# A change to a kernel

A Trainium2 kernel in Tile. Each change is traced through the code before it is run; then its result is given, and at the end why.

## The inputs

From the reference program:

~~~python
D_MODEL = 2048
BATCH = 1
SEQ = 256
DEPTH = 1
RET_HEADS = 4
RET_DV = D_MODEL // RET_HEADS
RET_DK = RET_DV // 2
RET_CHUNK = 256
RET_THETA = 10000.0
ATT_HEAD_DIM = 64
ATT_HEADS = D_MODEL // ATT_HEAD_DIM
ATT_KV_HEADS = ATT_HEADS // 8
WINDOW = 128
ATT_BLOCK = WINDOW
ROPE_THETA = 500000.0
ROPE_DIM = ATT_HEAD_DIM // 4
D_FF = ((-(-8 * D_MODEL // 3) + 255) // 256) * 256
DEEPNORM_ALPHA = (2.0 * DEPTH) ** 0.25
DEEPNORM_BETA = (8.0 * DEPTH) ** -0.25
LN_EPS = 1e-5
GN_EPS = 1e-5
kernel_name = 'hybrid_retention_swa_sink_deepnorm'
_drawn_inputs = setup_inputs
def setup_inputs(seed: int = 0) -> dict:
    key = jax.random.key(seed)
    ks = jax.random.split(key, 16)
    f32 = jnp.float32
    x = jax.random.normal(ks[0], (BATCH, SEQ, D_MODEL), f32)
    start = jax.random.randint(ks[1], (BATCH, 1), 0, 1024, dtype=jnp.int32)
    positions = start + jnp.arange(SEQ, dtype=jnp.int32)[None, :]
    sizes = _in_proj_sizes()
    scales = _in_proj_scales()
    seg_keys = jax.random.split(ks[2], len(sizes))
    w_in = jnp.concatenate(
        [jax.random.normal(sk, (DEPTH, D_MODEL, sz), f32) * (D_MODEL ** -0.5 * sc)
         for sk, sz, sc in zip(seg_keys, sizes, scales)], axis=-1)
    ret_gn_g = 1.0 + 0.02 * jax.random.normal(ks[3], (DEPTH, RET_HEADS * RET_DV), f32)
    ret_gn_b = 0.02 * jax.random.normal(ks[4], (DEPTH, RET_HEADS * RET_DV), f32)
    att_sinks = 0.5 * jax.random.normal(ks[5], (DEPTH, ATT_HEADS), f32)
    w_out = jax.random.normal(ks[6], (DEPTH, D_MODEL, D_MODEL), f32) * (D_MODEL ** -0.5 * DEEPNORM_BETA)
    ln1_g = 1.0 + 0.02 * jax.random.normal(ks[7], (DEPTH, D_MODEL), f32)
    ln1_b = 0.02 * jax.random.normal(ks[8], (DEPTH, D_MODEL), f32)
    w_gate = jax.random.normal(ks[9], (DEPTH, D_MODEL, D_FF), f32) * (D_MODEL ** -0.5 * DEEPNORM_BETA)
    w_up = jax.random.normal(ks[10], (DEPTH, D_MODEL, D_FF), f32) * (D_MODEL ** -0.5 * DEEPNORM_BETA)
    w_down = jax.random.normal(ks[11], (DEPTH, D_FF, D_MODEL), f32) * (D_FF ** -0.5 * DEEPNORM_BETA)
    ln2_g = 1.0 + 0.02 * jax.random.normal(ks[12], (DEPTH, D_MODEL), f32)
    ln2_b = 0.02 * jax.random.normal(ks[13], (DEPTH, D_MODEL), f32)
    return {'x': x, 'positions': positions, 'w_in': w_in, 'ret_gn_g': ret_gn_g,
            'ret_gn_b': ret_gn_b, 'att_sinks': att_sinks, 'w_out': w_out,
            'ln1_g': ln1_g, 'ln1_b': ln1_b, 'w_gate': w_gate, 'w_up': w_up,
            'w_down': w_down, 'ln2_g': ln2_g, 'ln2_b': ln2_b}
def setup_inputs(seed=0):
    import zlib
    import numpy as np
    out = dict(_drawn_inputs(seed))
    spreads = {}
    factors = {'ret_gn_g': 28.672,
     'ret_gn_b': 27.774,
     'att_sinks': 60.668,
     'ln1_g': 7.593,
     'ln1_b': 7.7,
     'ln2_g': 8.407,
     'ln2_b': 8.045}
    for name, (base, spread) in spreads.items():
        noise = np.random.default_rng([zlib.crc32(name.encode()), seed]).standard_normal(out[name].shape)
        drawn = base * np.exp(spread * noise) if base else spread * noise
        out[name] = jnp.asarray(drawn.astype(out[name].dtype))
    for name, factor in factors.items():
        out[name] = (out[name] * factor).astype(out[name].dtype)
    return out
~~~

## The kernel

This version passes the check below. Parts that the changes do not touch are left out, as marked.

~~~python
import math
from contextlib import ExitStack
import numpy as np
import concourse.bass as bass
import concourse.tile as tile
from concourse import mybir
F32 = mybir.dt.float32
F32R = mybir.dt.float32r
I32 = mybir.dt.int32
AF = mybir.ActivationFunctionType
ALU = mybir.AluOpType
RIGHT = "right"
P = 128
SEQ = 256
DM = 2048
DFF = 5632
C = 512
KT = DM // P
KB = 4
KS = 4
HD = 64
NSPL = 3
NSPL0 = 3
NWARM = 3
TD = 14
CP = 1
NQ = 3
NX = 2
PG = 4
NGEN = 3
PC = 2
NH = 32
NKV = 4
RH = 4
ALPHA = 2.0 ** 0.25
EPS = 1e-5
NEG = -3.0e38
TWO_PI = 2.0 * math.pi
PI_LO = 3.1415925
FREQ_HEX = (
# ... lines 41 to 53 left out
NFR = 136
LINE = 64
NFL = 160
XT = 2
def _split_const(v, grid, parts):
    out = []
    for i in range(parts - 1):
        g = 2.0 ** grid[i]
        q = round(v / g) * g
        out.append(q)
        v -= q
    out.append(v)
    return out
INV2PI = 1.0 / TWO_PI
def _frac_scaled(e):
    from fractions import Fraction
    pi = Fraction(31415926535897932384626433832795028841971693993751, 10 ** 49)
    v = Fraction(2) ** e / (2 * pi)
    return v - round(v)
def _digits(e, g1, g2):
    v = _frac_scaled(e)
    s = 2.0 ** e
    out = []
    for g in (g1, g2):
        from fractions import Fraction
        q = Fraction(2) ** g
        d = round(v / q) * q
        out.append(float(d) / s)
        v -= d
    out.append(float(v) / s)
    return out
def layer_kernel(ctx, tc, a, out):
    nc = tc.nc
    PS = bass.MemoryType.PSUM
    const = ctx.enter_context(tc.tile_pool(name="const", bufs=1))
    edge = ctx.enter_context(tc.tile_pool(name="edge", bufs=1, side=RIGHT))
    edge.tile([P, 24], F32, name="edge")
    rawp = ctx.enter_context(tc.tile_pool(name="raw", bufs=3))
    spl = ctx.enter_context(tc.tile_pool(name="spl", bufs=NSPL))
    psc = ctx.enter_context(ExitStack())
    psp = {}
    def banks(*kinds):
        psc.close()
        psp.clear()
        for nm, nb in kinds:
            psp[nm] = psc.enter_context(tc.tile_pool(name=nm, bufs=nb, space=PS, reuse_waits="tile"))
    SPLIT = (("acc", 4), ("tr", 2), ("mx", 2))
    banks(*SPLIT)
    def bank(kind, shape):
        if "all" in psp:
            return psp["all"].tile(shape, F32, name="bank")
        return psp[kind].tile(shape, F32, name=kind)
    small = ctx.enter_context(tc.tile_pool(name="small", bufs=4))
    bg = []
    class Job:
        def __init__(self, gen, deps=()):
            self.gen, self.deps, self.over, self.hold = gen, list(deps), False, False
            bg.append(self)
        def ready(self):
            return all(d.over for d in self.deps)
        def step(self):
            try:
                self.hold = bool(next(self.gen))
            except StopIteration:
                self.over, self.hold = True, False
                bg.remove(self)
    def pump(n):
        for _ in range(n):
            for j in [j for j in bg if j.ready()][:NGEN]:
                j.step()
    def drain():
        while bg:
            pump(1)
    def settle():
        while any(j.hold for j in bg):
            for j in [j for j in bg if j.hold]:
                j.step()
    class Chunk:
        def __init__(self, src, nk, lhs, done, sizes=None, order=None, wide=False):
            self.wide = wide
            self.src, self.nk, self.lhs, self.done = src, nk, lhs, done
            sizes = sizes or [KB] * (nk // KB)
            self.blocks = []
            self.steps = []
            k = 0
            for n in sizes:
                self.blocks.append((k, n))
                for i in range(0, n, KS):
                    m = min(KS, n - i)
                    self.steps.append((k + i, m, len(self.blocks) - 1, i))
                k += n
            ns = len(self.steps)
            self.order = order(ns) if order else [(i, (0, 1)) for i in range(ns)]
            self.raw = {}
            self.hl = {}
            self.uses = {}
            self.left = [nk, nk]
            for i, ts in self.order:
                self.uses[i] = self.uses.get(i, 0) + 1
            self.acc = [None, None]
        def extra(self, i):
            return self.wide and i % 4 in (1, 3)
        def slot(self, i):
            if self.extra(i):
                return "spx", XT
            return ("spl", NSPL) if self.src is not None else ("spl0", NSPL0)
        def dma(self, b):
            k, n = self.blocks[b]
            if self.src is None:
                x_dma(b)
                self.raw[b] = xraw[b][:, :, SEQ:]
                return
            r = rawp.tile([P, KB, C], F32, name="raw")
            if n == KB:
                nc.sync.dma_start(out=r, in_=self.src[k // KB])
            else:
                o = k % KB
                nc.sync.dma_start(out=r[:, 0:n], in_=self.src[k // KB][:, o:o + n])
            self.raw[b] = r
        def cast(self, i):
            k, m, b, o = self.steps[i]
            r = self.raw[b][:, o:o + m]
            if self.src is None:
                h = ini.tile([P, max(XS), C], F32R, name="wh1", bufs=NSPL0)
                l = ini.tile([P, max(XS), C], F32R, name="wl1", bufs=NSPL0)
            elif self.extra(i):
                h = sc["spx"].tile([P, KS, C], F32R, name="wh2")
                l = sc["spx"].tile([P, KS, C], F32R, name="wl2")
            else:
                h = spl.tile([P, KS, C], F32R, name="wh")
                l = spl.tile([P, KS, C], F32R, name="wl")
            nc.scalar.copy(out=h[:, 0:m], in_=r)
            nc.vector.tensor_sub(out=l[:, 0:m], in0=r, in1=h[:, 0:m].bitcast(F32))
            self.hl[i] = (h, l)
        def mm(self, i, ts):
            k0, m, _, _ = self.steps[i]
            wh, wl = self.hl[i]
            for j in range(m):
                k = k0 + j
                for t in ts:
                    if self.acc[t] is None:
                        self.acc[t] = bank("acc", [P, C])
                    st = self.left[t] == self.nk
                    self.left[t] -= 1
                    sp = self.left[t] == 0
                    xh, xl = self.lhs(k, t)
                    nc.tensor.matmul(self.acc[t], lhsT=xh, rhs=wh[:, j], start=st, stop=False)
                    nc.tensor.matmul(self.acc[t], lhsT=xh, rhs=wl[:, j], start=False, stop=False)
                    nc.tensor.matmul(self.acc[t], lhsT=xl, rhs=wh[:, j], start=False, stop=sp)
            self.uses[i] -= 1
            if not self.uses[i]:
                del self.hl[i]
                return 1
            return 0
        def finish(self, ts):
            for t in ts:
                if self.left[t] == 0:
                    self.done(self, t)
    class PairChunk:
        FORM = {"R": (("P1", "A11", 0), ("C11", "A12", 1), ("C12", "S4", 2)),
                "T": (("P5", "S1", 0), ("P7", "S3", 1), ("P6", "S2", 2), ("C21", "A22", 3))}
        def __init__(self, src, seq, lhs, lhs_s, mid, done, quiet=False):
            self.quiet = quiet
            self.src, self.blocks, self.lhs, self.lhs_s, self.mid, self.done = src, seq, lhs, lhs_s, mid, done
            self.steps = []
            self.need = {}
            for b, (kind, kp) in enumerate(seq):
                for u in ("RT" if kind == "S" else "s"):
                    self.steps.append((u, kp, b))
                    for p, _ in self.parts(u, kp):
                        self.need[p] = self.need.get(p, 0) + 1
            self.order = [(i, (0, 1)) for i in range(len(self.steps))]
            self.left = dict(self.need)
            self.raw = {}
            self.hl = {}
            self.acc = {}
            self.at = 0
            self.last_s = max([i for i, st in enumerate(self.steps) if st[0] == "T"], default=-1)
        def parts(self, u, kp):
            if u == "s":
                out_ = []
                for j, (kk, c) in enumerate(((0, 1), (0, 0), (1, 0), (1, 1))):
                    for t in range(2):
                        out_.append((f"C{t + 1}{c + 1}", (j, 2 * kp + kk, t)))
                return out_
            return [(p, (j, x)) for p, x, j in self.FORM[u]]
        def slot(self, i):
            return ("sp2", 1) if self.steps[i][0] == "T" else ("spl", NSPL)
        def dma(self, b):
            r = rawp.tile([P, KB, C], F32, name="raw")
            nc.sync.dma_start(out=r, in_=self.src[self.blocks[b][1]])
            self.raw[b] = r
        def cast(self, i):
            u, kp, b = self.steps[i]
            r = self.raw[b]
            if u == "R":
                x = sc["tp"].tile([P, 4, C], F32, name="tsum")
# ... lines 251 to 254 left out
            if u == "T":
                h = sc["sp2"].tile([P, KS, C], F32R, name="th")
                l = sc["sp2"].tile([P, KS, C], F32R, name="tl")
                r, h_, l_ = self.tsum, h, l
            else:
                h = spl.tile([P, KS, C], F32R, name="wh")
                l = spl.tile([P, KS, C], F32R, name="wl")
                h_, l_ = h, l
                if u == "R":
                    r, h_, l_ = r[:, 1:4], h[:, 0:3], l[:, 0:3]
            nc.scalar.copy(out=h_, in_=r)
            nc.vector.tensor_sub(out=l_, in0=r, in1=h_.bitcast(F32))
            self.hl[i] = (h, l)
        def mm(self, i, ts):
            u, kp, b = self.steps[i]
            wh, wl = self.hl.pop(i)
            for p, arg in self.parts(u, kp):
                j = arg[0]
                if u == "s":
                    xh, xl = self.lhs(arg[1], arg[2])
                elif arg[1][0] == "A":
                    xh, xl = self.lhs(2 * kp + int(arg[1][2]) - 1, int(arg[1][1]) - 1)
                else:
                    xh, xl = self.lhs_s(kp, int(arg[1][1]) - 1)
                if p not in self.acc:
                    self.acc[p] = bank("acc", [P, C])
                st = self.left[p] == self.need[p]
                self.left[p] -= 1
                sp = self.left[p] == 0
                nc.tensor.matmul(self.acc[p], lhsT=xh, rhs=wh[:, j], start=st, stop=False)
                nc.tensor.matmul(self.acc[p], lhsT=xh, rhs=wl[:, j], start=False, stop=False)
                nc.tensor.matmul(self.acc[p], lhsT=xl, rhs=wh[:, j], start=False, stop=sp)
            self.at = i
            return 1
        def finish(self, ts):
            if self.at == self.last_s:
                self.mid(self)
            if self.at == len(self.steps) - 1:
                self.done(self)
    LOOK_B = 3
    XB = 4
    class Stream:
        def __init__(self):
            self.steps = []
            self.casts = []
            self.blocks = []
            self.si = self.ci = self.bi = 0
            self.live = {}
            self.precast = {}
        def add(self, ch):
            nb = len(self.blocks)
            self.blocks += [(ch, b) for b in range(len(ch.blocks))]
            self.casts += [(ch, i, nb + st[2]) for i, st in enumerate(ch.steps)]
            self.steps += [(ch, i, ts) for i, ts in ch.order]
        def ahead(self):
            while True:
                cb = self.casts[min(self.ci, len(self.casts) - 1)][2]
                while self.bi < min(len(self.blocks), cb + LOOK_B):
                    ch, b = self.blocks[self.bi]
                    ch.dma(b)
                    self.bi += 1
                if self.ci >= len(self.casts):
                    return
                ch, i, _ = self.casts[self.ci]
                nm, cap = ch.slot(i)
                if self.live.get(nm, 0) >= cap:
                    return
                if self.ci in self.precast:
                    self.precast.pop(self.ci)()
                ch.cast(i)
                self.ci += 1
                self.live[nm] = self.live.get(nm, 0) + 1
        def run(self, upto, pieces):
            while self.si < upto:
                self.ahead()
                ch, i, ts = self.steps[self.si]
                self.live[ch.slot(i)[0]] -= ch.mm(i, ts)
                self.si += 1
                ch.finish(ts)
                if not getattr(ch, "quiet", False):
                    pump(pieces)
                elif ch.last_s <= ch.at < len(ch.steps) - 2:
                    pump(PG)
                elif ch.at == len(ch.steps) - 2:
                    settle()
    stream = Stream()
    jobs = {}
    NC0 = P + NFR
    cst = const.tile([P, LINE * -(-NC0 // LINE)], F32, name="cst")
    ident = cst[:, 0:P]
    freq = cst[:, P:NC0]
    halfpi = const.tile([P, LINE], F32, name="halfpi")[:, 0:1]
    nc.gpsimd.memset(halfpi, math.pi / 2)
    def bcast_cols(dram, c0, n):
        return dram[0:1, c0:c0 + n].broadcast_to([P, n])
    def split_evict(dst_h, dst_l, src):
        nc.scalar.copy(out=dst_h, in_=src)
        nc.vector.tensor_sub(out=dst_l, in0=src, in1=dst_h.bitcast(F32))
    def rsqrt(dst, var):
        t = small.tile([P, 1], F32, name="rs")
        nc.vector.tensor_scalar(out=t, in0=var, scalar1=EPS, scalar2=None, op0=ALU.add)
        nc.vector.reciprocal(out=t, in_=t)
        nc.scalar.activation(out=dst, in_=t, func=AF.Sqrt)
    inp = ExitStack()
    xp = inp.enter_context(tc.tile_pool(name="xp", bufs=1))
    xh = xp.tile([P, KT, SEQ], F32R, name="xh")
    xl = xp.tile([P, KT, SEQ], F32R, name="xl")
    att = xp.tile([P, 2, DM], F32, name="att")
    st_all = xp.tile([P, RH, 384], F32, name="st_all")
    xsc = ExitStack()
    xa = xsc.enter_context(tc.tile_pool(name="xa", bufs=1))
    msk = xa.tile([P, RH * 384 + 256], F32, name="msk")
    dmask = msk[:, 0:RH * 384].rearrange("p (h c) -> p h c", h=RH)
    bmask = msk[:, RH * 384:]
    sinks = xa.tile([P, LINE], F32, name="sinks")[:, 0:NH]
    cosr = xa.tile([P, 2, NFL], F32, name="cosr")[:, :, 0:NFR]
    sinr = xa.tile([P, 2, NFL], F32, name="sinr")[:, :, 0:NFR]
    sinn = xa.tile([P, 2, NFL], F32, name="sinn")[:, :, 0:NFR]
    kT = xa.tile([P, NKV, SEQ], F32, name="kT")
    kvt = xa.tile([P, 2, C], F32, name="kvt")
    isc = ExitStack()
    ini = isc.enter_context(tc.tile_pool(name="ini", bufs=1))
    warm = ini.tile([P, P + C], F32, name="warm")
    nc.gpsimd.memset(warm, 0.0)
    nc.scalar.copy(out=halfpi, in_=halfpi)
# ... lines 380 to 384 left out
    XS = [1, 1, 2, 2, 2, 2, 2, 2, 2]
    xraw = {}
    def x_dma(b):
        k = sum(XS[:b])
        r = ini.tile([P, max(XS), SEQ + C], F32, name="xraw", bufs=XB)
        nc.sync.dma_start(out=r[:, 0:XS[b]], in_=a["xw"][:, k:k + XS[b]])
        xraw[b] = r
        if b == 2:
            nc.scalar.dma_start(out=cst[:, 0:NC0], in_=a["consts"][:, 0:NC0])
            xraw["pos"] = xa.tile([P, LINE], I32, name="posi")[:, 0:2]
            nc.scalar.dma_start(out=xraw["pos"], in_=a["pos"])
    def x_cast(b):
        k = sum(XS[:b])
        ks = slice(k, k + XS[b])
        r = xraw[b][:, 0:XS[b], 0:SEQ]
        nc.scalar.copy(out=xh[:, ks], in_=r)
        nc.vector.tensor_sub(out=xl[:, ks], in0=r, in1=xh[:, ks].bitcast(F32))
    def lhs_x(k, t):
        return xh[:, k, t * P:(t + 1) * P], xl[:, k, t * P:(t + 1) * P]
    def tables():
        for _ in range(TD):
            yield
        room = att.rearrange("p t d -> p (t d)")
        at = [0]
        def take():
            v = room[:, at[0]:at[0] + 2 * NFL].rearrange("p (t d) -> p t d", t=2)[:, :, 0:NFR]
            at[0] += 2 * NFL
            return v
        posi = xraw["pos"]
        posf = xa.tile([P, LINE], F32, name="posf")[:, 0:2]
# ... lines 415 to 461 left out
    def rot_small(x16, t, n):
        sh = [P, n, 2, 8]
        t1 = ap_.tile([P, n, 2, 8], F32, name="ra")
        t2 = ap_.tile([P, n, 2, 8], F32, name="rb")
        cs = cosr[:, t, 128:136].unsqueeze(1).unsqueeze(1).broadcast_to(sh)
        sp = sinr[:, t, 128:136].unsqueeze(1).broadcast_to([P, n, 8])
        sn = sinn[:, t, 128:136].unsqueeze(1).broadcast_to([P, n, 8])
        nc.vector.tensor_mul(out=t1, in0=x16, in1=cs)
        nc.vector.tensor_mul(out=t2[:, :, 0], in0=x16[:, :, 1], in1=sn)
        nc.vector.tensor_mul(out=t2[:, :, 1], in0=x16[:, :, 0], in1=sp)
        nc.vector.tensor_add(out=x16, in0=t1, in1=t2)
    def transpose4(srcs, pin=False):
        ps = bank("tr", [P, 4, P])
        for i, s in enumerate(srcs):
            m = nc.tensor.transpose(ps[:, i], s, ident)
            if pin and i == 0:
                tc.keep_in_program_order(m)
        return ps
    def done_akv(ch, t):
        nc.scalar.copy(out=kvt[:, t], in_=ch.acc[t])
        if t:
            jobs["akv"] = Job(akv_bg(), [jobs["tab"]])
    def akv_bg():
        for t in range(2):
            rot_small(kvt[:, t, 0:256].rearrange("p (h d) -> p h d", d=HD)[:, :, 0:16].rearrange("p h (a b) -> p h a b", a=2), t, NKV)
            kd = ap_.tile([P, NKV, 2, HD], F32, name="kd")
            kv_ = kvt[:, t, 0:256].rearrange("p (h d) -> p h d", d=HD)
            for u in range(2):
                nc.vector.tensor_copy(out=kd[:, :, u], in_=kv_)
            yield
            ps = transpose4([kd[:, g].rearrange("p a d -> p (a d)") for g in range(NKV)])
            yield
            nc.scalar.copy(out=kT[:, :, t * P:(t + 1) * P], in_=ps)
            yield
    def done_aq(ch, t, g):
        q = ap_.tile([P, C], F32, name="q", bufs=4)
        nc.scalar.copy(out=q, in_=ch.acc[t])
        Job(attention(g, t, q), [jobs["akv"]])
    def attention(g, t, q):
        for _ in range(3 * t):
# ... lines 502 to 504 left out
        ps = transpose4([q[:, i * P:(i + 1) * P] for i in range(4)])
        yield
        qT = ap_.tile([P, 4, P], F32, name="qT")
        nc.scalar.copy(out=qT, in_=ps)
        yield
        nk = t + 1
        W = nk * P
        per = C // W
        sm = ap_.tile([P, 8, W], F32, name="sm")
        mx = small.tile([P, 8], F32, name="mx8")
        sums = small.tile([P, 8], F32, name="sums")
# ... lines 516 to 526 left out
        es = small.tile([P, 8], F32, name="es")
        nc.vector.tensor_sub(out=es, in0=sinks[:, g * 8:g * 8 + 8], in1=mx)
        nm = small.tile([P, 8], F32, name="nm")
# ... lines 530 to 540 left out
        for j in range(8 // per):
            ps = transpose4([sm[:, j * per + i, b * P:(b + 1) * P] for i in range(per) for b in range(nk)])
            yield
            pT = ap_.tile([P, 4, P], F32, name="pT")
            nc.scalar.copy(out=pT, in_=ps)
            yield
            for i in range(per):
                h = j * per + i
                for b in range(nk):
                    nc.tensor.matmul(po[:, h], lhsT=pT[:, i * nk + b], rhs=kvt[:, b, 256 + g * HD:256 + (g + 1) * HD],
                                     start=b == 0, stop=b == nk - 1)
        yield
# ... lines 553 to 555 left out
    def done_rqk(ch, t, which, pair):
        if t == 0:
            rT[which] = ap_.tile([P, 4, SEQ], F32, name=f"r{which}T", bufs=1)
        dst = rT[which]
        r = ap_.tile([P, 2, 2, P], F32, name="rt", bufs=4)
        t2 = ap_.tile([P, 2, 2, P], F32, name="rt2", bufs=2)
# ... lines 562 to 569 left out
        jobs[which, t] = Job(rqk_bg(dst, t, r))
        if which == "k" and t:
            jobs["sc", pair] = Job(scores(rT["q"], rT["k"], pair), [jobs[w, u] for w in "qk" for u in range(2)])
    def rqk_bg(dst, t, r):
        rf = r.rearrange("p h a d -> p (h a) d")
        ps = transpose4([rf[:, i] for i in range(4)])
        yield
        nc.scalar.copy(out=dst[:, :, t * P:(t + 1) * P], in_=ps)
        yield
    def scores(qT, kTt, pair):
        for i in range(2):
            h = pair * 2 + i
            ps = bank("mx", [P, 384])
            for d in range(2):
                nc.tensor.matmul(ps[:, 0:256], lhsT=kTt[:, i * 2 + d, 0:P], rhs=qT[:, i * 2 + d, :], start=d == 0, stop=d == 1)
            for d in range(2):
                nc.tensor.matmul(ps[:, 256:384], lhsT=kTt[:, i * 2 + d, P:SEQ], rhs=qT[:, i * 2 + d, P:SEQ], start=d == 0, stop=d == 1)
            yield
            nc.vector.tensor_mul(out=st_all[:, h], in0=ps, in1=dmask[:, h])
            yield
    sl = {}
    def head(j):
        v = gp.tile([P, 2, C], F32, name="v")
        gg = gp.tile([P, C], F32, name="gg")
        gb = gp.tile([P, C], F32, name="gb")
        nc.sync.dma_start(out=gg, in_=bcast_cols(a["gn_g"], j * C, C))
        nc.sync.dma_start(out=gb, in_=bcast_cols(a["gn_b"], j * C, C))
        y = gp.tile([P, 2, C], F32, name="y")
        sl[j] = (y, v, gg, gb)
    def done_rv(ch, t, j):
        if t == 0:
            head(j)
        y, v, gg, gb = sl[j]
        nc.scalar.copy(out=v[:, t], in_=ch.acc[t])
        if t:
            jobs["y", j] = Job(inner(j, v, y, gg, gb), [jobs["sc", j // 2]])
    def inner(j, v, y, gg, gb):
        for t in range(2):
            ps = bank("mx", [P, C])
            nc.tensor.matmul(ps, lhsT=st_all[:, j, t * P:(t + 1) * P], rhs=v[:, 0], start=True, stop=t == 0)
            if t:
                nc.tensor.matmul(ps, lhsT=st_all[:, j, 256:384], rhs=v[:, 1], start=False, stop=True)
            yield 1
            bs = small.tile([P, 6], F32, name="bs")
            mv = small.tile([P, 2], F32, name="mv")
            rs = small.tile([P, 1], F32, name="rsd")
            nc.vector.bn_stats(out=bs, in_=ps)
            nc.vector.bn_aggr(out=mv, in_=bs)
            rsqrt(rs, mv[:, 1:2])
            yield 1
            nc.vector.scalar_tensor_tensor(out=y[:, t], in0=ps, scalar=mv[:, 0:1], in1=gg, op0=ALU.subtract, op1=ALU.mult)
            yield
            nc.vector.scalar_tensor_tensor(out=y[:, t], in0=y[:, t], scalar=rs, in1=gb, op0=ALU.mult, op1=ALU.add)
            yield
    def gate(ch, t, j, kind):
        sg = gp.tile([P, C], F32, name="sg", bufs=4)
        nc.scalar.activation(out=sg, in_=ch.acc[t], func=AF.Sigmoid)
        if kind == "r":
            nc.vector.tensor_mul(out=sg, in0=sg, in1=ch.acc[t])
        sgs[t] = sg
        if t:
            jobs["y", j] = Job(gate_bg(j, kind, sl[j][0], list(sgs)), [jobs["y", j]])
    sgs = [None, None]
    def gate_bg(j, kind, y, sgs):
        cols = slice(j * C, (j + 1) * C)
        for t in range(2):
            if kind == "b":
# ... lines 637 to 643 left out
                yield
            else:
                nc.vector.tensor_mul(out=y[:, t], in0=y[:, t], in1=sgs[t])
                yield
    def mids(ch):
        tp, acc = sc["tp"], ch.acc
        s1 = tp.tile([P, C], F32, name="s1")
        vx = tp.tile([P, C], F32, name="vx")
        w = tp.tile([P, C], F32, name="w")
        x5 = tp.tile([P, C], F32, name="x5")
        nc.scalar.copy(out=s1, in_=acc["P1"])
        nc.vector.tensor_add(out=vx, in0=s1, in1=acc["P6"])
        nc.vector.tensor_add(out=w, in0=vx, in1=acc["P5"])
        nc.vector.tensor_add(out=vx, in0=vx, in1=acc["P7"])
        nc.vector.tensor_add(out=x5, in0=vx, in1=acc["P5"])
        ev["t"] = (s1, vx, w, x5)
    def done_va(ch, j):
        acc = ch.acc
        s1, vx, w, x5 = ev["t"]
        head(j)
        y, v, gg, gb = sl[j]
        nc.vector.tensor_add(out=v[:, 0], in0=s1, in1=acc["C11"])
        nc.vector.tensor_add(out=w, in0=w, in1=acc["C12"])
        nc.vector.tensor_add(out=v[:, 1], in0=vx, in1=acc["C21"])
        nc.vector.tensor_add(out=x5, in0=x5, in1=acc["C22"])
        sg = [gp.tile([P, C], F32, name="sg", bufs=4) for _ in range(2)]
        nc.scalar.activation(out=sg[0], in_=w, func=AF.Sigmoid)
        nc.scalar.activation(out=sg[1], in_=x5, func=AF.Sigmoid)
        jobs["y", j] = Job(inner(j, v, y, gg, gb), [jobs["sc", j // 2]])
        jobs["y", j] = Job(gate_bg(j, "a", y, sg), [jobs["y", j]])
    def done_rb(ch, j):
        acc = ch.acc
        s1, vx, w, x5 = ev["t"]
        nc.vector.tensor_add(out=s1, in0=s1, in1=acc["C11"])
        nc.vector.tensor_add(out=w, in0=w, in1=acc["C12"])
        nc.vector.tensor_add(out=vx, in0=vx, in1=acc["C21"])
        nc.vector.tensor_add(out=x5, in0=x5, in1=acc["C22"])
        for kind, xs in (("r", (s1, vx)), ("b", (w, x5))):
            sg = [gp.tile([P, C], F32, name="sg", bufs=4) for _ in range(2)]
            for t in range(2):
                nc.scalar.activation(out=sg[t], in_=xs[t], func=AF.Sigmoid)
                if kind == "r":
                    nc.vector.tensor_mul(out=sg[t], in0=sg[t], in1=xs[t])
            jobs["y", j] = Job(gate_bg(j, kind, sl[j][0], sg), [jobs["y", j]])
    def pair_seq(n):
        sq = []
        for kp in range(n):
            sq += [("S", kp), ("s", n + kp)]
        return sq + [("s", kp) for kp in range(2 * n, KT // 2)]
    def lhs_xs(kp, i):
        return xsum[0][:, i, kp], xsum[1][:, i, kp]
    xsum = []
    ev = {}
    sc = {}
    win = a["w_in"]
    def inchunk(i, done):
        stream.add(Chunk([win[i - 1, b] for b in range(KT // KB)] if i else None, KT, lhs_x, done, sizes=None if i else XS))
    n = 0
    inchunk(n, done_akv); n += 1
    mark_0 = len(stream.steps) - 1
    for g in range(NKV):
        inchunk(n, lambda ch, t, g=g: done_aq(ch, t, g)); n += 1
    for pr in range(2):
        inchunk(n, lambda ch, t, pr=pr: done_rqk(ch, t, "q", pr)); n += 1
        inchunk(n, lambda ch, t, pr=pr: done_rqk(ch, t, "k", pr)); n += 1
    mark_a = len(stream.steps) + 3
    inchunk(n, lambda ch, t: done_rv(ch, t, 0)); n += 1
    inchunk(n, lambda ch, t: gate(ch, t, 0, "a")); n += 1
    mark_g = len(stream.steps)
    for i in range(7):
        j = (i + 1) // 2
        stream.add(PairChunk([a["w_ip"][i, kp] for kp in range(KT // 2)], pair_seq(NX), lhs_x, lhs_xs, mids,
                             lambda ch, j=j, f=done_va if i % 2 else done_rb: f(ch, j), quiet=True))
    mark_p = len(stream.steps)
    mark_b = mark_p + 3
    def lhs_m(k, t):
        return mh[:, k, t * P:(t + 1) * P], ml[:, k, t * P:(t + 1) * P]
    def stagger(keep):
        def f(ns):
            lo = range(ns - keep, ns)
            return [(i, (0, 1)) for i in range(ns - keep)] + [(i, (0,)) for i in lo] + [(i, (1,)) for i in lo]
        return f
    def stagger_first(keep):
        def f(ns):
            lo = range(keep)
            return [(i, (0,)) for i in lo] + [(i, (1,)) for i in lo] + [(i, (0, 1)) for i in range(keep, ns)]
        return f
    def norm(t):
        mv = small.tile([P, 2], F32, name="mv")
        rs = small.tile([P, 1], F32, name="rsd")
        nc.vector.bn_aggr(out=mv, in_=sc["stats"][:, t])
        rsqrt(rs, mv[:, 1:2])
        return mv, rs
    def ln(t, g, b, cols, mv, rs):
        z = sc["hres"][:, t, cols]
        nc.vector.scalar_tensor_tensor(out=z, in0=z, scalar=mv[:, 0:1], in1=g[:, cols], op0=ALU.subtract, op1=ALU.mult)
        nc.vector.scalar_tensor_tensor(out=z, in0=z, scalar=rs, in1=b[:, cols], op0=ALU.mult, op1=ALU.add)
    def ln1(t):
        hres, hh, hl = sc["hres"], sc["hh"], sc["hl"]
        mv, rs = norm(t)
        tk = slice(t * P, (t + 1) * P)
        for c in range(4):
            ln(t, gains["ln1_g"], gains["ln1_b"], slice(c * C, (c + 1) * C), mv, rs)
            for _ in range(1 if c else 4):
                yield
            ps = transpose4([hres[:, t, (c * 4 + i) * P:(c * 4 + i + 1) * P] for i in range(4)], pin=True)
            yield
            split_evict(hh[:, c * 4:c * 4 + 4, tk], hl[:, c * 4:c * 4 + 4, tk], ps)
    def ln2(t):
        if t:
            wp = bank("acc", [P, C])
            for _ in range(3):
                tc.keep_in_program_order(nc.tensor.matmul(wp, lhsT=ident, rhs=gains["ln2_b"][:, 0:C], start=True, stop=True))
        mv, rs = norm(t)
        if t:
            cols = slice(CP * C, (CP + 1) * C)
            g, b, zg, ps = gains["ln2_g"], gains["ln2_b"], sc["zg"], bank("acc", [P, C])
            nm = small.tile([P, 1], F32, name="rsd")
            nc.vector.tensor_scalar(out=nm, in0=mv[:, 0:1], scalar1=-1.0, scalar2=None, op0=ALU.mult)
            dg = sc["dg"]
            nc.scalar.activation(out=dg[:, 0], in_=ident, func=AF.Copy, scale=rs)
            nc.scalar.activation(out=dg[:, 1], in_=dg[:, 0], func=AF.Copy, scale=nm)
# ... lines 766 to 776 left out
    def preload_sqrt():
        t = small.tile([P, 1], F32, name="rs")
        nc.scalar.activation(out=t, in_=halfpi, func=AF.Sqrt)
    def resid(ch, t, c, scale, stats):
        hres = sc["hres"]
        cols = slice(c * C, (c + 1) * C)
        nc.vector.scalar_tensor_tensor(out=hres[:, t, cols], in0=hres[:, t, cols], scalar=scale, in1=ch.acc[t], op0=ALU.mult, op1=ALU.add)
        if stats:
            nc.vector.bn_stats(out=sc["stats"][:, t, c], in_=hres[:, t, cols])
    def done_out(ch, t, c):
        if c == 2 and t == 1:
            preload_sqrt()
        resid(ch, t, c, ALPHA, True)
        if c == 3:
            Job(ln1(t))
# ... lines 792 to 795 left out
    def lhs_h(k, t):
        return sc["hh"][:, k, t * P:(t + 1) * P], sc["hl"][:, k, t * P:(t + 1) * P]
    pTs = {}
    sgf = {}
    def done_g(ch, t, c):
        if t == 0:
            sgf[c] = sc["fp"].tile([P, 2, C], F32, name="sg2", bufs=1)
        nc.scalar.activation(out=sgf[c][:, t], in_=ch.acc[t], func=AF.Silu)
    def done_u(ch, t, c):
        sg = sgf[c]
        nc.vector.tensor_mul(out=sg[:, t], in0=sg[:, t], in1=ch.acc[t])
        if t == 0:
            pTs[c] = (sc["pp"].tile([P, 4, SEQ], F32R, name="ph"), sc["pp"].tile([P, 4, SEQ], F32R, name="pl"))
        Job(u_bg(sg, t, *pTs[c]))
    def u_bg(sg, t, ph, pl):
        yield
        yield
        ps = transpose4([sg[:, t, i * P:(i + 1) * P] for i in range(4)])
        yield
        tk = slice(t * P, (t + 1) * P)
        split_evict(ph[:, :, tk], pl[:, :, tk], ps)
        yield
    def done_d(ch, t, half, c):
        if half == 2 and c == 2 and t == 1:
            preload_sqrt()
        resid(ch, t, c, 1.0 if half else ALPHA, half == 2)
        if half == 2 and c == CP and t == 1:
            nc.vector.tensor_mul(out=sc["zg"], in0=sc["hres"][:, t, c * C:(c + 1) * C], in1=gains["ln2_g"][:, c * C:(c + 1) * C])
        if half == 2 and c == 3:
            ln2(t)
    def lhs_s(kp, i):
        return sc["sh"][:, i, kp], sc["sl"][:, i, kp]
    def hsums(hh, hl, sh, sl_, n):
        for kp in range(n):
            h2 = sc["tp"].tile([P, 2, 2, P], F32, name="s1")
            sm = sc["tp"].tile([P, 4, P], F32, name="vx")
            ks = slice(2 * kp, 2 * kp + 2)
            nc.vector.tensor_add(out=h2.rearrange("p k t c -> p k (t c)"), in0=hh[:, ks].bitcast(F32), in1=hl[:, ks].bitcast(F32))
            nc.vector.tensor_add(out=sm[:, 0], in0=h2[:, 0, 1], in1=h2[:, 1, 1])
            nc.vector.tensor_sub(out=sm[:, 1], in0=sm[:, 0], in1=h2[:, 0, 0])
            nc.vector.tensor_sub(out=sm[:, 2], in0=h2[:, 0, 1], in1=h2[:, 0, 0])
            nc.vector.tensor_sub(out=sm[:, 3], in0=h2[:, 1, 0], in1=sm[:, 1])
            split_evict(sh[:, :, kp], sl_[:, :, kp], sm)
            yield
    def mid_gu(ch):
        mids(ch)
        flush()
    def flush():
        for arg in ev.pop("u", []):
            Job(u_bg(*arg))
    def done_gu(ch, f):
        acc = ch.acc
        s1, vx, w, x5 = ev["t"]
        sg = sc["fp"].tile([P, 2, C], F32, name="sg2", bufs=1)
        pTs[f] = (sc["pp"].tile([P, 4, SEQ], F32R, name="ph"), sc["pp"].tile([P, 4, SEQ], F32R, name="pl"))
        nc.vector.tensor_add(out=sg[:, 0], in0=s1, in1=acc["C11"])
        nc.scalar.activation(out=sg[:, 0], in_=sg[:, 0], func=AF.Silu)
        nc.vector.tensor_add(out=w, in0=w, in1=acc["C12"])
        nc.vector.tensor_add(out=sg[:, 1], in0=vx, in1=acc["C21"])
        nc.scalar.activation(out=sg[:, 1], in_=sg[:, 1], func=AF.Silu)
        nc.vector.tensor_mul(out=sg[:, 0], in0=sg[:, 0], in1=w)
        nc.vector.tensor_add(out=x5, in0=x5, in1=acc["C22"])
        nc.vector.tensor_mul(out=sg[:, 1], in0=sg[:, 1], in1=x5)
        ev["u"] = [(sg, t, *pTs[f]) for t in range(2)]
        if f + 1 in (4, 8, 11):
            flush()
    parts = ((0, 4), (4, 8), (8, 11))
    seq = pair_seq(NQ)
    for part, (f0, f1) in enumerate(parts):
        for f in range(f0, f1):
            if f == 0:
                stream.add(Chunk([a["w_gu0"][0, b] for b in range(KT // KB)], KT, lhs_h, lambda ch, t: done_g(ch, t, 0),
                                 order=stagger_first(4), wide=True))
                mark_d = len(stream.steps)
                stream.add(Chunk([a["w_gu0"][1, b] for b in range(KT // KB)], KT, lhs_h, lambda ch, t: done_u(ch, t, 0)))
                mark_u = len(stream.steps)
            else:
                stream.add(PairChunk([a["w_gu"][f - 1, kp] for kp in range(KT // 2)], seq, lhs_h, lhs_s, mid_gu,
                                     lambda ch, f=f: done_gu(ch, f)))
        if part == 2:
            mark_e = len(stream.steps)
        nk = (f1 - f0) * 4
        def lhs_p(k, t, f0=f0):
            ph, pl = pTs[f0 + k // 4]
            return ph[:, k % 4, t * P:(t + 1) * P], pl[:, k % 4, t * P:(t + 1) * P]
        for c in range(4):
            stream.add(Chunk([a["w_down"][c, f0 + b] for b in range(nk // KB)], nk, lhs_p, lambda ch, t, part=part, c=c: done_d(ch, t, part, c),
                             order=stagger(NSPL) if part == 2 and c == 3 else None))
    i = 0
    for b, n in enumerate(XS):
        stream.precast[i] = lambda b=b: x_cast(b)
        i += -(-n // KS)
    jobs["tab"] = Job(tables())
# ... lines 889 to 893 left out
    ap_ = asc.enter_context(tc.tile_pool(name="ap", bufs=2, side=RIGHT))
    stream.run(mark_a, PC)
    drain()
    asc.close()
    xsc.close()
    msc = ExitStack()
    mp = msc.enter_context(tc.tile_pool(name="mp", bufs=1, side=RIGHT))
    mh = mp.tile([P, KT, SEQ], F32R, name="mh")
    ml = mp.tile([P, KT, SEQ], F32R, name="ml")
    gsc = ExitStack()
    xq = gsc.enter_context(tc.tile_pool(name="xq", bufs=1))
    xsum[:] = [xq.tile([P, 4, NX, P], F32R, name=nm) for nm in ("xsh", "xsl")]
    sc["tp"] = gsc.enter_context(tc.tile_pool(name="tp", bufs=1))
    sc["sp2"] = gsc.enter_context(tc.tile_pool(name="sp2", bufs=1))
    gp = gsc.enter_context(tc.tile_pool(name="gp", bufs=1, side=RIGHT))
    Job(hsums(xh, xl, xsum[0], xsum[1], NX))
    stream.run(mark_g, PC)
    banks(("all", 8))
    stream.run(mark_p, PC)
    banks(*SPLIT)
    stream.run(mark_b, PC)
    drain()
    gsc.close()
    inp.close()
    fsc = ctx.enter_context(ExitStack())
    fp = fsc.enter_context(tc.tile_pool(name="fp", bufs=2))
    hp = fsc.enter_context(tc.tile_pool(name="hp", bufs=1))
    gsc = ExitStack()
    gn = gsc.enter_context(tc.tile_pool(name="gn", bufs=1))
    sc["spx"] = gsc.enter_context(tc.tile_pool(name="spx", bufs=XT))
    sc["fp"] = fp
    sc["hres"] = hp.tile([P, 2, DM], F32, name="hres")
    sc["hh"] = hp.tile([P, KT, SEQ], F32R, name="hh")
    sc["hl"] = hp.tile([P, KT, SEQ], F32R, name="hl")
    sc["sh"] = hp.tile([P, 4, NQ, P], F32R, name="sh")
    sc["sl"] = hp.tile([P, 4, NQ, P], F32R, name="sl")
    sc["stats"] = hp.tile([P, 2, 4, 8], F32, name="stats1")[:, :, :, 0:6]
    nc.sync.dma_start(out=sc["hres"], in_=a["x"].rearrange("(t p) d -> p t d", p=P))
    gains = {}
    for nm in ("ln1_g", "ln1_b"):
        gains[nm] = gn.tile([P, DM], F32, name=nm)
        nc.sync.dma_start(out=gains[nm], in_=bcast_cols(a[nm], 0, DM))
    stream.run(mark_d, PC)
    gsc.close()
    msc.close()
    ppc = ctx.enter_context(ExitStack())
    sc["pp"] = ppc.enter_context(tc.tile_pool(name="pp", bufs=4, side=RIGHT))
    sc["tp"] = ppc.enter_context(tc.tile_pool(name="tp", bufs=1, side=RIGHT))
    sc["sp2"] = ppc.enter_context(tc.tile_pool(name="sp2", bufs=1, side=RIGHT))
    Job(hsums(sc["hh"], sc["hl"], sc["sh"], sc["sl"], NQ))
    stream.run(mark_u, PC)
    banks(("all", 8))
    sc["stats"] = hp.tile([P, 2, 4, 8], F32, name="stats2")[:, :, :, 0:6]
    stream.run(mark_e, PC)
    for nm, tg in (("ln2_g", "hh"), ("ln2_b", "hl")):
        gains[nm] = hp.tile([P, DM], F32, name=tg)
        nc.sync.dma_start(out=gains[nm], in_=bcast_cols(a[nm], 0, DM))
    sc["zg"] = hp.tile([P, C], F32, name="sh")
    sc["dg"] = hp.tile([P, 2, P], F32, name="sl")
    stream.run(len(stream.steps), PC)
    drain()
def _consts():
    fr = np.frombuffer(bytes.fromhex("".join(FREQ_HEX)), dtype="<f4")
    ident = np.eye(P, dtype=np.float32)
    lg = np.log(1.0 - np.exp2(-5.0 - np.arange(RH))).astype(np.float32).astype(np.float64)
    m = np.arange(P)[:, None]
    c = np.arange(SEQ)[None, :]
    d = c - m
    dec = np.where(d[None] >= 0, np.exp(lg[:, None, None] * np.maximum(d, 0)[None]), 0.0)
    dec = (dec.astype(np.float32) * np.float32((DM // RH // 2) ** -0.5))
    dec = np.concatenate([dec, dec[:, :, :P]], axis=2)
    q = np.arange(P)[:, None]
    k = np.arange(2 * P)[None, :]
    dist = q + P - k
    band = np.where((dist >= 0) & (dist < P), 0.0, NEG).astype(np.float32)
    return np.ascontiguousarray(np.concatenate(
        [ident, np.broadcast_to(fr, (P, NFR)), dec.transpose(1, 0, 2).reshape(P, -1), band], axis=1).astype(np.float32))
def _blocks(w):
    k, n = w.shape
    return np.ascontiguousarray(w.reshape(k // C, KB, P, n // C, C).transpose(3, 0, 2, 1, 4))
def _pairs(w0, w1):
    k, n = w0.shape
    w = np.stack([w0, w1]).reshape(2, k // (2 * P), 2, P, n // C, C)
    w = w.transpose(4, 1, 3, 2, 0, 5).reshape(n // C, k // (2 * P), P, 4, C)
    return np.ascontiguousarray(w[:, :, :, [1, 0, 2, 3]])
def _in_cols():
    order = [np.arange(8192, 8704)]
    order += [np.arange(6144 + g * C, 6144 + (g + 1) * C) for g in range(NKV)]
    for pr in range(2):
        order += [np.arange(pr * C, (pr + 1) * C), np.arange(1024 + pr * C, 1024 + (pr + 1) * C)]
    for j in range(4):
        for base in (2048, 8704, 4096, 10752):
            order.append(np.arange(base + j * C, base + (j + 1) * C))
    return np.concatenate(order)
def kernel(**inputs):
# ... lines 989 to 1011 left out
    aps = {n: nc.dram_tensor("in_" + n, v.shape, mybir.dt.from_np(v.dtype), kind="ExternalInput").ap() for n, v in arrays.items()}
    out = nc.dram_tensor("out_h", (SEQ, DM), F32, kind="ExternalOutput").ap()
# ... lines 1014 to 1019 left out
~~~

## The check

Each version is built for the chip and then run in the instruction-level simulator with its race detector on. The run must end, and the outputs must be finite and agree with the reference within bounds. A version can fail by a data race, a semaphore race, a deadlock, NaN or inf, wrong values, a read of memory that it has not written, or a refusal by the build. The simulator fills memory that was never written with NaN and refuses most reads of bytes that still belong to an earlier tile. Tile gives a tile its slot at its first write; tiles of one tag take their slots in the order in which the code first writes them, while other ready work may be reordered; a deadlock over slots is found when the kernel is built.

## Change 1, to the kernel above

~~~diff
--- before.py
+++ after.py
@@ -24,8 +24,8 @@
 NWARM = 3
 TD = 14
 CP = 1
-NQ = 3
-NX = 2
+NQ = 4
+NX = 3
 PG = 4
 NGEN = 3
 PC = 2
@@ -143,6 +143,7 @@
                     self.steps.append((k + i, m, len(self.blocks) - 1, i))
                 k += n
             ns = len(self.steps)
+            self.corder = range(ns)
             self.order = order(ns) if order else [(i, (0, 1)) for i in range(ns)]
             self.raw = {}
             self.hl = {}
@@ -212,7 +213,7 @@
     class PairChunk:
         FORM = {"R": (("P1", "A11", 0), ("C11", "A12", 1), ("C12", "S4", 2)),
                 "T": (("P5", "S1", 0), ("P7", "S3", 1), ("P6", "S2", 2), ("C21", "A22", 3))}
-        def __init__(self, src, seq, lhs, lhs_s, mid, done, quiet=False):
+        def __init__(self, src, seq, lhs, lhs_s, mid, done, quiet=False, far=()):
             self.quiet = quiet
             self.src, self.blocks, self.lhs, self.lhs_s, self.mid, self.done = src, seq, lhs, lhs_s, mid, done
             self.steps = []
@@ -229,6 +230,13 @@
             self.acc = {}
             self.at = 0
             self.last_s = max([i for i, st in enumerate(self.steps) if st[0] == "T"], default=-1)
+            self.far = {i for i, st in enumerate(self.steps) if st[0] == "s" and st[1] in far}
+            self.corder = []
+            for i, (u, kp, b) in enumerate(self.steps):
+                at = len(self.corder)
+                if i in self.far:
+                    at -= 2 if self.steps[i - 1][0] == "T" else 1
+                self.corder.insert(at, i)
         def parts(self, u, kp):
             if u == "s":
                 out_ = []
@@ -263,7 +271,11 @@
                 if u == "R":
                     r, h_, l_ = r[:, 1:4], h[:, 0:3], l[:, 0:3]
             nc.scalar.copy(out=h_, in_=r)
-            nc.vector.tensor_sub(out=l_, in0=r, in1=h_.bitcast(F32))
+            if i in self.far:
+                nc.scalar.activation(out=l_, in_=h_.bitcast(F32), func=AF.Copy, scale=-1.0)
+                nc.gpsimd.dma_start(out=l_, in_=self.src[kp], accum_op=ALU.add)
+            else:
+                nc.vector.tensor_sub(out=l_, in0=r, in1=h_.bitcast(F32))
             self.hl[i] = (h, l)
         def mm(self, i, ts):
             u, kp, b = self.steps[i]
@@ -302,9 +314,13 @@
             self.live = {}
             self.precast = {}
         def add(self, ch):
-            nb = len(self.blocks)
-            self.blocks += [(ch, b) for b in range(len(ch.blocks))]
-            self.casts += [(ch, i, nb + st[2]) for i, st in enumerate(ch.steps)]
+            at = {}
+            for i in ch.corder:
+                b = ch.steps[i][2]
+                if b not in at:
+                    at[b] = len(self.blocks)
+                    self.blocks.append((ch, b))
+                self.casts.append((ch, i, at[b]))
             self.steps += [(ch, i, ts) for i, ts in ch.order]
         def ahead(self):
             while True:
@@ -589,7 +605,7 @@
             yield
     sl = {}
     def head(j):
-        v = gp.tile([P, 2, C], F32, name="v")
+        v = [gp.tile([P, C], F32, name="sg", bufs=4) for _ in range(2)]
         gg = gp.tile([P, C], F32, name="gg")
         gb = gp.tile([P, C], F32, name="gb")
         nc.sync.dma_start(out=gg, in_=bcast_cols(a["gn_g"], j * C, C))
@@ -600,15 +616,15 @@
         if t == 0:
             head(j)
         y, v, gg, gb = sl[j]
-        nc.scalar.copy(out=v[:, t], in_=ch.acc[t])
+        nc.scalar.copy(out=v[t], in_=ch.acc[t])
         if t:
             jobs["y", j] = Job(inner(j, v, y, gg, gb), [jobs["sc", j // 2]])
     def inner(j, v, y, gg, gb):
         for t in range(2):
             ps = bank("mx", [P, C])
-            nc.tensor.matmul(ps, lhsT=st_all[:, j, t * P:(t + 1) * P], rhs=v[:, 0], start=True, stop=t == 0)
+            nc.tensor.matmul(ps, lhsT=st_all[:, j, t * P:(t + 1) * P], rhs=v[0], start=True, stop=t == 0)
             if t:
-                nc.tensor.matmul(ps, lhsT=st_all[:, j, 256:384], rhs=v[:, 1], start=False, stop=True)
+                nc.tensor.matmul(ps, lhsT=st_all[:, j, 256:384], rhs=v[1], start=False, stop=True)
             yield 1
             bs = small.tile([P, 6], F32, name="bs")
             mv = small.tile([P, 2], F32, name="mv")
@@ -662,9 +678,9 @@
         s1, vx, w, x5 = ev["t"]
         head(j)
         y, v, gg, gb = sl[j]
-        nc.vector.tensor_add(out=v[:, 0], in0=s1, in1=acc["C11"])
+        nc.vector.tensor_add(out=v[0], in0=s1, in1=acc["C11"])
         nc.vector.tensor_add(out=w, in0=w, in1=acc["C12"])
-        nc.vector.tensor_add(out=v[:, 1], in0=vx, in1=acc["C21"])
+        nc.vector.tensor_add(out=v[1], in0=vx, in1=acc["C21"])
         nc.vector.tensor_add(out=x5, in0=x5, in1=acc["C22"])
         sg = [gp.tile([P, C], F32, name="sg", bufs=4) for _ in range(2)]
         nc.scalar.activation(out=sg[0], in_=w, func=AF.Sigmoid)
@@ -713,7 +729,7 @@
     for i in range(7):
         j = (i + 1) // 2
         stream.add(PairChunk([a["w_ip"][i, kp] for kp in range(KT // 2)], pair_seq(NX), lhs_x, lhs_xs, mids,
-                             lambda ch, j=j, f=done_va if i % 2 else done_rb: f(ch, j), quiet=True))
+                             lambda ch, j=j, f=done_va if i % 2 else done_rb: f(ch, j), quiet=True, far=(NX + 1, NX + 3)))
     mark_p = len(stream.steps)
     mark_b = mark_p + 3
     def lhs_m(k, t):
@@ -871,7 +887,7 @@
                 mark_u = len(stream.steps)
             else:
                 stream.add(PairChunk([a["w_gu"][f - 1, kp] for kp in range(KT // 2)], seq, lhs_h, lhs_s, mid_gu,
-                                     lambda ch, f=f: done_gu(ch, f)))
+                                     lambda ch, f=f: done_gu(ch, f), far=(NQ + 1, NQ + 3)))
         if part == 2:
             mark_e = len(stream.steps)
         nk = (f1 - f0) * 4
@@ -925,8 +941,6 @@
     sc["hres"] = hp.tile([P, 2, DM], F32, name="hres")
     sc["hh"] = hp.tile([P, KT, SEQ], F32R, name="hh")
     sc["hl"] = hp.tile([P, KT, SEQ], F32R, name="hl")
-    sc["sh"] = hp.tile([P, 4, NQ, P], F32R, name="sh")
-    sc["sl"] = hp.tile([P, 4, NQ, P], F32R, name="sl")
     sc["stats"] = hp.tile([P, 2, 4, 8], F32, name="stats1")[:, :, :, 0:6]
     nc.sync.dma_start(out=sc["hres"], in_=a["x"].rearrange("(t p) d -> p t d", p=P))
     gains = {}
@@ -936,6 +950,9 @@
     stream.run(mark_d, PC)
     gsc.close()
     msc.close()
+    hq = fsc.enter_context(tc.tile_pool(name="hq", bufs=1))
+    sc["sh"] = hq.tile([P, 4, NQ, P], F32R, name="sh")
+    sc["sl"] = hq.tile([P, 4, NQ, P], F32R, name="sl")
     ppc = ctx.enter_context(ExitStack())
     sc["pp"] = ppc.enter_context(tc.tile_pool(name="pp", bufs=4, side=RIGHT))
     sc["tp"] = ppc.enter_context(tc.tile_pool(name="tp", bufs=1, side=RIGHT))
@@ -948,8 +965,8 @@
     for nm, tg in (("ln2_g", "hh"), ("ln2_b", "hl")):
         gains[nm] = hp.tile([P, DM], F32, name=tg)
         nc.sync.dma_start(out=gains[nm], in_=bcast_cols(a[nm], 0, DM))
-    sc["zg"] = hp.tile([P, C], F32, name="sh")
-    sc["dg"] = hp.tile([P, 2, P], F32, name="sl")
+    sc["zg"] = hq.tile([P, C], F32, name="sh")
+    sc["dg"] = hq.tile([P, 2, P], F32, name="sl")
     stream.run(len(stream.steps), PC)
     drain()
 def _consts():
~~~

### Trace

1. Hunks in order.
- `NQ` 3→4, `NX` 2→3: changes `pair_seq`, the shapes of `xsum` and `sc["sh"]`/`sc["sl"]`, and the `hsums` trips.
- `Chunk.corder = range(ns)`: identity cast order.
- `PairChunk` gains `far` and `corder`: reorders casts, tags `wh`/`wl` (`spl`, 3), `th`/`tl` (`sp2`, 1), `tsum`.
- `cast`: for far steps `l_` (F32R) is written by an activation, then by an accumulating GpSimd DMA from `self.src[kp]`.
- `Stream.add`: `blocks` and `casts` follow `corder`; tag `raw` (3 slots).
- `head`, `done_rv`, `inner`, `done_va`: `v` becomes two tiles of tag `sg` (4 slots); tag `v` goes.
- `far=(4, 6)` for `w_ip`, `far=(5, 7)` for `w_gu`.
- `sh`/`sl`, then `zg`/`dg`, move from `hp` to a new pool `hq`, opened after `gsc.close()` and `msc.close()`.

2. Coverage. `pair_seq(3)` gives S0, s3, S1, s4, S2, s5, s6, s7. `pair_seq(4)` gives S0, s4, S1, s5, S2, s6, S3, s7, and `range(8, 8)` is empty. Each kp in 0..7 appears once, and `hsums` fills kp 0..n-1 of sums shaped `[P, 4, n, P]`.

3. Is `mid` still before `done` for NQ=4? Steps are 0 R0, 1 T0, 2 s4, 3 R1, 4 T1, 5 s5, 6 R2, 7 T2, 8 s6, 9 R3, 10 T3, 11 s7. `last_s` = 10 and the last step is 11, so `ev["t"]` is set before `done_gu` reads it. For NX=3 the steps are 0..10 with `last_s` = 7. The quiet branch pumps at steps 7 and 8 and calls `settle()` at 9.

4. Cast order, NQ=4. Far steps are 5 and 11, both after a T, so `at -= 2`. `corder` = 0,1,2,5,3,4,6,7,8,11,9,10. Is every step cast before its `mm`? Assume `sp2` is free at the start. Casts 0, 1, 2, 5 fill `spl` with {0,2,5}. After mm0, cast 3 is issued and 4 blocks on `sp2`. After mm1, cast 4; after mm2, cast 6; 7 blocks until mm4. After mm4, casts 7 and 8 give `spl` {5,6,8}. After mm5, cast 11; after mm6, cast 9; after mm7, cast 10. `self.hl.pop(i)` always finds its entry. A T10 of the previous chunk runs mm before the next T1 is needed.

5. Cast order, NX=3. Far steps are 5 (after T1, −2) and 9 (s6, after s5, −1). `corder` = 0,1,2,5,3,4,6,7,9,8,10. Up to mm3 the run matches step 4. After mm4, casts 7 and 9 give {5,6,9}. After mm5, cast 8; after mm6, cast 10. No entry is missing, and `live` never exceeds 3, so a `spl` slot is free or owed to an already written matmul at every first write.

6. `tsum` and `raw`. In both orders each R is directly followed by its T, so `self.tsum` belongs to the right pair. Lines 251 to 254 of `cast` are left out and are not judged. Block order for NQ=4 is 0,1,3,2,4,5,7,6. `bi < cb + 3` issues block cb+2 only when all casts of block cb−1 are written, so three `raw` slots suffice. `ch.dma(b)` keys `self.raw` by the chunk's own b.

7. Tag `sg` with `v` in it. `done_va` writes v[0], v[1], sg[0], sg[1]: four tiles in four slots. The next `done_rb` writes four more. Are the readers of the old tiles written before the new writes? Jobs of chunk i are pumped in chunk i+1 at steps 7 and 8 (8 pumps), then `settle()`. `inner` yields 1,1,–,–,1,1,–,–. Its last matmul on `v[1]` is in pump 5, before `done_rb` at step 10. `gate_bg` kind "a" depends on `inner` and is still unwritten, so sg[0] and sg[1] stay live. Kind "r" takes the two `v` slots. Kind "b" needs the "a" slots: its Sigmoid on ScalarE waits for the remaining `inner` and `gate_bg` "a" VectorE work.

8. Does that close a cycle? Before the change, "a" held two slots, "r" took two and "b" also waited for the "a" slots, with the same pump counts. The `gate_bg` "a" work reads `y` and sg only. After 8 pumps t=1 is fully written, `rsqrt` included, so the "a" multiplies need nothing from ScalarE. The following `done_va` needs four free slots where it earlier needed two. Eight pumps then cover "a" (3 steps), "r" (3 steps) and only the start of "b". So v[0] and v[1] take the "r" slots, while the second Sigmoid waits on the rest of "b". That part of `gate_bg` is left out. A slot deadlock is possible here but is not shown by the printed lines.

9. The far cast values. `h_` is the F32R rounding of `r`, `l_ = -h_`, and the DMA adds `self.src[kp]`. For an "s" block, `dma` loads `self.src[self.blocks[b][1]]`, the same kp, shape [P,4,C] against `l` [P,KS,C]. The sum is r − h, as `tensor_sub` gave. The activation write, the DMA read-modify-write and the matmul read are on one tile under Tile's dependency tracking.

10. Is the DMA legal? `nc.gpsimd.dma_start(out=l_, in_=self.src[kp], accum_op=ALU.add)` has destination dtype `F32R` (`name="wl"`) and a float32 source, the same tensor that fills the F32 `raw`. The Trainium skill, "DMA: Bandwidth & Descriptors", ties accumulate and cast to the GpSimd queue, which is met. It also states that a float32r destination always casts. So this one instruction both accumulates and casts, into a tile then read as the `rhs` of a float32r matmul. The Trainium skill does not say that the two may be combined. Every other F32R tile in the printed code is written by ScalarE or VectorE, and this is the first DMA writer of one. The legality is open, and a refusal would come at build time.

11. Space and pool order. `xsum` grows by 2 × 4 × 128 × 4 = 4096 B, and tag `v` frees 2 × 512 × 4 = 4096 B, so that phase is level. `hq` takes 2 × 8192 = 16384 B against 12288 B in `hp`. It opens after `gn` and `spx` close, so the phase before `mark_d` shrinks by 12288 B.

12. The last phase grows by 4096 B. In bytes per partition: raw 24576, spl 49152, fp 4096, hp 16384×3 + 2×256 = 49664, hq 16384, pp 32768, sp2 16384. For tp, tsum is 8192 and s1, vx, w, x5 are 4×2048, giving 16384. The sum is 209408. `cst` 1280, `halfpi` 256 and `edge` 96 bring it to 211040, plus `small` (about eight tags × 4 slots × 32 B ≈ 1024), about 212064. The Trainium skill, "SBUF — State Buffer", gives about 208 KiB usable, 212992 B. Against that figure the margin is about 900 B, so it fits narrowly by this count, with the padding of `small` uncertain.

13. `hq` readers. `hsums` writes `sc["sh"]`/`sc["sl"]` after `hq` opens. Matmuls that read `lhs_s` run only after `mark_u`. `zg` (2048 B) and `dg` (1024 B) reuse the tags after `mark_e`, within 8192 B.

14. Weighing. Indices, cast order, `raw`, `spl` and the far arithmetic close. Three points stay open, all at build. First is the accumulating, casting DMA into the F32R tile `wl` (step 10), met at the first far cast while the kernel is traced, on every schedule. Second is an SBUF total within about 1 KiB of the page's figure (step 12). Third is a possible slot cycle on `sg` (step 8). The first two share one outcome and come earliest, so the forecast is a refusal by the build.

Verdict before the run: the build refuses it (chance of passing: 36 in 100).

### Result

The version read memory that it had not written, or went out of bounds.

~~~text
RuntimeError: Attempt to read data for sbuf tensor ph_9651 (id: 1268) accessed memory that's potentially conflicting with
  - ph_7947 (line 866, 
~~~

## Trying a fix

The refused read is of `ph_9651`; the earlier owner is `ph_7947`, made on line 866, `pTs[f]` in `done_gu`. The message is cut there. With tag `ph` at four slots, f=10 follows f=6. `NQ = 4` moves `mid_gu` to step 10, leaving one `pump(2)` before `done_gu` at step 11, where NQ=3 left three. The f=9 jobs have then had 2 nexts, and `flush()` at f=10 queues two more behind them. `NGEN = 3` holds back f=10's t=1 job: 0 nexts after step 11, 1 after down step 0, 3 after step 1. Its `split_evict` is next 4, but down step 2 already reads `pTs[10]`. Parts of four f read one step later. The repair must advance the old jobs first; pumping in `done_gu` before `sg2` is rewritten does, and leaves `NGEN` alone elsewhere.

~~~diff
--- before.py
+++ after.py
@@ -861,4 +861,5 @@
             Job(u_bg(*arg))
     def done_gu(ch, f):
+        pump(2)
         acc = ch.acc
         s1, vx, w, x5 = ev["t"]
~~~

The old jobs reach next 4 before `flush()`. Both end in the first pump after step 11, so f=10's t=1 job has 1 next there, 3 after down step 0 and 4 after step 1, before the read at step 2. The two old transposes now precede the new `sg2` write; four `C` banks are live and `mids` releases four, so banks suffice. No space is added. Values of the far casts remain unproven, a smaller risk. Chance of passing: 83 in 100.

The patched version passed the check.

The pass confirms that the early read of `ph` is gone and that the far casts and the space total hold in the simulator; the patched version was not run on a chip. The patch cures the fault, because `split_evict` is now written before its reader. It also pumps at every paired f, though f=10 alone needed it. Calling `pump(2)` there only is another place, untested. No part of the change is given up. Two statements made before the run need correction. Down step 1's two rounds give f=10's t=1 job nexts 4 and 5, so it has 5 after step 1, not 4; `split_evict` is still written before step 2. The repair also need not advance the old jobs first: by the same count `NGEN = 4` would put next 4 after down step 0, which is untested.

## Why change 1 failed

The rule comes from the code: a tile's write must stand before its read in the order in which the program is written, and in chunks that are not `quiet` only `pump` advances a job, three jobs per round. With `NQ = 3`, six rounds finished the older jobs before the new ones were queued. A chip would be harmed too: the matmul, written before the write, takes stale data (not run).

The trace in hindsight. Step 3 found the deciding number and used it for one reader only: "`last_s` = 10 and the last step is 11, so `ev["t"]` is set before `done_gu` reads it." `mid_gu` also calls `flush()`, and no step visited `u_bg`, `lhs_p` or the pump count between `done_gu` and the down chunks. All of these are printed, along with `NGEN`, `PC` and `parts`.

Step 8 made the same slip in the earlier phase: "with the same pump counts" does not hold. With `NX = 2`, `last_s` was 4 of steps 0..9, so the quiet branch pumped at steps 4 to 7, 16 rounds against 8 now. Those 16 rounds wrote `inner` and `gate_bg` "a" in full before `done_rb`, so "b" did not wait on unwritten work before the change. That loss did not make this version fail, since the patched version keeps it.

Step 14 placed every open point at the build, but the fault was outside its list and came in the simulator. It ranked step 10's open question first with no rule against it. The patched version keeps the accumulating DMA into `wl`, the SBUF total of step 12 (its sum of 209408 recounts correctly) and the shared `sg` tag of step 8. The build accepted all three. That DMA has not been run on a chip.

To carry over. When a constant moves the step at which background generator jobs start, recount every job's advances under the per-round cap, up to the first written reader of its output. Do this for the shortest consuming loop as well.
